# Modulated transformer block: FFN, attention plus recurrent mixer, second FFN

A Trainium2 kernel in Tile, and a series of changes to it. Each change is traced through the code, then its result is given.

Activations and weights are split into float32r high and low parts, and each product is three TensorE matmuls accumulated in PSUM banks. An FFN computes its first `direct` blocks with plain products in two halves of 512 columns (`part`, `finish`). The remaining blocks use seven products per block over sums and differences that `sums`, `differences` and `mix` prepare on ScalarE, VectorE and GpSimd. `sums` and `first_needs` are generators, stepped between matmul groups so that this preparation falls beside TensorE work. Tiles rotate through tagged slots ("t4" 22, "u" 3, "v" 2, "wh" and "wl" 4 each), and inside `tc.manual_schedule` the listed engines follow the order of the code.

## The inputs

The reference program's inputs, by name, type and shape:

~~~text
x: float32 [1, 1024, 1024]
c: float32 [1, 1024]
w_ada: float32 [1, 1024, 9216]
b_ada: float32 [1, 9216]
norm_pre: float32 [1, 3, 1024]
norm_post: float32 [1, 3, 1024]
ffn1_w_gu: float32 [1, 1024, 5632]
ffn1_w_down: float32 [1, 2816, 1024]
w_in: float32 [1, 1024, 5632]
rel_bias: float32 [1, 8, 257]
conv_w: float32 [1, 4, 1024]
conv_b: float32 [1, 1024]
lru_wa: float32 [1, 16, 64, 64]
lru_ba: float32 [1, 1024]
lru_wx: float32 [1, 16, 64, 64]
lru_bx: float32 [1, 1024]
lru_lambda: float32 [1, 1024]
w_att_o: float32 [1, 512, 1024]
w_rec_o: float32 [1, 1024, 1024]
w_out: float32 [1, 1024, 1024]
ffn2_w_gu: float32 [1, 1024, 5632]
ffn2_w_down: float32 [1, 2816, 1024]
~~~

## The kernel

This version passes the check below. Parts that the changes do not touch are left out, as marked.

~~~python
from contextlib import ExitStack
from functools import partial
from types import SimpleNamespace
import concourse.bass as bass
import concourse.tile as tile
from concourse import mybir
from concourse.masks import make_identity
from concourse._compat import with_exitstack
F32 = mybir.dt.float32
F32R = mybir.dt.float32r
BF16 = mybir.dt.bfloat16
AF = mybir.ActivationFunctionType
ALU = mybir.AluOpType
PE_ENGINE = mybir.EngineType.PE
CORE_ENGINES = {PE_ENGINE, mybir.EngineType.DVE, mybir.EngineType.Activation, mybir.EngineType.Pool}
ALL_ENGINES = {
    mybir.EngineType.PE, mybir.EngineType.DVE, mybir.EngineType.Activation, mybir.EngineType.Pool, mybir.EngineType.SP
}
PSUM = bass.MemoryType.PSUM
DRAM = bass.MemoryType.DRAM
P = 128
S = 1024
D = 1024
KB = D // P
SB = S // P
DFF = 2816
NF = DFF // P
HEADS = 8
HD = 64
AW = 512
EPS = 1e-6
NEG = -1e30
HEAD_WAIT = 13
LATE = 6
FIRST_NEEDS = (1,) * 8
L_WAIT = 11
SHARE = (3, 4, 4, 5, 5)
LEFT = 40.0
GATES = (2, 0, 2, 4)
NORM_ACT = ()
DIRECT = {0: 4, 2: 3}
KEPT_FROM = 5
FIRST_HALF = (((0, 1), (), ()), ((2, 3), (0,), ()), ((), (1, 2), ()), ((), (3,), (0, 1)), ((), (), (2, 3)))
@with_exitstack
# ... lines 45 to 51 left out
):
# ... lines 53 to 57 left out
    cpool = ctx.enter_context(tc.tile_pool(name="cpool", bufs=1))
    hpool = ctx.enter_context(tc.tile_pool(name="hpool", bufs=16))
    wpool = ctx.enter_context(tc.tile_pool(name="wpool", bufs=4))
    pool = ctx.enter_context(tc.tile_pool(name="pool", bufs=1))
    dpool = ctx.enter_context(tc.tile_pool(name="dpool", bufs=1, space=DRAM))
    cnt = [0]
    tmp = [None]
    def nm(s):
        cnt[0] += 1
        return f"{s}_{cnt[0]}"
    def t4(name, dtype=F32, shape=(P, 1024)):
        return pool.tile(list(shape), dtype, tag="t4", bufs=22, name=nm(name))
    def tu(name, dtype=F32, shape=(P, 1024)):
        return tmp[0].tile(list(shape), dtype, tag="u", bufs=3, name=nm(name))
    def tv(name, shape=(P, 512)):
        return tmp[0].tile(list(shape), F32, tag="v", bufs=2, name=nm(name))
    def small(name, n=1):
        return cpool.tile([P, n], F32, tag=f"small{n}", bufs=12 if n == 1 else 2, name=nm(name))
    ident = cpool.tile([P, P], F32, name="ident")
    make_identity(nc, ident)
    ones_r = cpool.tile([P, P], F32R, name="ones_r")
    nc.vector.tensor_scalar(ones_r, ident, 0.0, 1.0, op0=ALU.mult, op1=ALU.add)
    ones = ones_r.bitcast(F32)
    nhalf = cpool.tile([P, 1], F32, name="nhalf")
# ... lines 82 to 84 left out
    def bank(name):
        return ps[0].tile([P, 512], F32, tag="ps", bufs=nbank[0], name=nm(name))
    tr_home = ["tr"]
    def trbank(name):
        if tr_home[0] == "ps":
            return bank(name)
        return ps[0].tile([P, 512], F32, tag="tr", bufs=2, name=nm(name))
    colsA = cpool.tile([P, 104], F32, name="colsA")
    colsB = cpool.tile([P, 64], F32, name="colsB")
    def load_columns():
        rowsC = tu("rowsC", shape=(P, P))
        nc.scalar.dma_start(rowsC[0:8, :], c.rearrange("o (k p) -> (o k) p", p=P))
        rowsA = tu("rowsA", shape=(P, P))
        nc.scalar.dma_start(rowsA[0:72, :], b_ada.rearrange("o (k p) -> (o k) p", p=P))
        nc.scalar.dma_start(rowsA[72:96, :], norm_pre.rearrange("o s (k p) -> (o s k) p", p=P))
# ... lines 100 to 105 left out
    def add_columns():
        pa = column_home[0]
        nc.vector.tensor_copy(colsA[:, 8:104], pa[:, 8:104])
        nc.vector.tensor_scalar(colsA[:, 16:24], colsA[:, 16:24], 1.0, None, op0=ALU.add)
    def load_columns_b():
        rowsB = tu("rowsB", shape=(P, P))
        nc.scalar.dma_start(rowsB[0:32, :], conv_w.rearrange("o j (k p) -> (o j k) p", p=P))
        for i, v in enumerate((conv_b, lru_ba, lru_bx, lru_lambda)):
# ... lines 114 to 121 left out
    def split(raw, hi, lo, eng=None):
        nc.scalar.copy(hi, raw)
        (eng or nc.vector).tensor_tensor(lo, raw, hi.bitcast(F32), op=ALU.subtract)
    def prep(src, shape, eng=None, spare=False):
        raw = wpool.tile(shape, F32, tag="raw", bufs=3, name=nm("raw"))
# ... lines 127 to 129 left out
        else:
            hi = wpool.tile(shape, F32R, tag="wh", bufs=4, name=nm("wh"))
            lo = wpool.tile(shape, F32R, tag="wl", bufs=4, name=nm("wl"))
        split(raw, hi, lo, eng)
        return hi, lo
    def prep_cols(w, c0, rows=D, eng=None, spare=False):
        return prep(
            w[:, c0 : c0 + P].rearrange("(k p) n -> p k n", p=P), [P, rows // P, P], eng, spare
        )
    class Weights:
        def __init__(self, specs, ahead=2):
            self.specs, self.ahead, self.got = specs, ahead, {}
            self.order = list(specs)
            self.n = 0
        def fetch(self, n):
            while self.n < min(n, len(self.order)):
                k = self.order[self.n]
                self.got[k] = self.specs[k]()
                self.n += 1
        def __getitem__(self, key):
            self.fetch(self.order.index(key) + 1 + self.ahead)
            return self.got[key]
    c_act = cpool.tile([P, KB], F32, name="c_act")
    acol = [cpool.tile([P, KB], F32, name=f"acol{i}") for i in range(3)]
    scol = [cpool.tile([P, KB], F32, name=f"scol{i}") for i in range(3)]
    gtile = [None, None, None]
    raw_home = ["raw"]
    BANK = "needs a bank"
    def ada_acc(v, alloc):
        acc = alloc("acc")
        for k in range(KB):
# ... lines 161 to 164 left out
            else:
                raw = wpool.tile([P, 1024], F32, tag="raw", bufs=3, name=nm("rawa"))
# ... lines 167 to 198 left out
    first = cpool.tile([P, 2, KB], F32, name="first")
    scol[0] = first[:, 0, :]
    class FirstModulation:
        def __init__(self, j0, n, per):
            self.j0, self.n, self.per, self.tiles = j0, n, per, []
# ... lines 204 to 212 left out
        def raw(self, k):
            return self.tiles[k // self.per][:, k % self.per]
# ... lines 215 to 237 left out
    def brow(src_row):
        return bass.AP(tensor=src_row.tensor, offset=src_row.offset, ap=[[0, P], [1, D]])
    gate_d = {sub: dpool.tile([P, D], F32, name=f"gate{sub}") for sub in (1, 2)}
    def load_gate(sub):
        gtile[sub] = tmp[0].tile([P, D], F32, tag="gate", bufs=1, name=nm("gate"))
        nc.sync.dma_start(gtile[sub], gate_d[sub])
    def ada_gate(sub, res_w, alloc=tu):
# ... lines 245 to 249 left out
        g = tmp[0].tile([P, D], F32, tag="gate", bufs=1, name=nm("gate"))
        gtile[sub] = g
        bb = tu("bb")
        nc.sync.dma_start(bb, brow(b_ada[0, v * D : (v + 1) * D]))
        for h in range(2):
            sl = slice(h * 512, (h + 1) * 512)
            ah, al = (tmp[0].tile([P, 512], F32R, tag="junk", bufs=2, name=nm("acch")) for _ in range(2))
# ... lines 257 to 261 left out
            nc.vector.tensor_tensor(g[:, sl], pg, bb[:, sl], op=ALU.add)
        bb2 = tu("bb2")
        nc.sync.dma_start(bb2, brow(norm_post[0, sub]))
        nc.vector.scalar_tensor_tensor(g, g, res_w, bb2, op0=ALU.mult, op1=ALU.mult)
# ... lines 266 to 270 left out
    def bg(n=1, banks=True):
        for _ in range(n):
            while bgq and (banks or at[0] is not BANK):
                try:
                    at[0] = next(bgq[0])
                    break
                except StopIteration:
                    at[0] = None
                    bgq.pop(0)
    def bg_flush():
        while bgq:
            bg()
    def rstd_of(src, eps):
        junk = tmp[0].tile([P, D], BF16, tag="junk", bufs=2, name=nm("junk"))
        r = small("rstd")
        nc.scalar.activation(junk, src, AF.Square, scale=D ** -0.5, accum_out=r)
        nc.gpsimd.tensor_scalar(r, r, eps, None, op0=ALU.add)
        nc.gpsimd.tensor_tensor(r, r, nhalf, op=ALU.pow)
        return r
    def new_h():
        hh = [hpool.tile([P, S], F32R, tag="h", bufs=16, name=nm("hh")) for _ in range(KB)]
        hl = [hpool.tile([P, S], F32R, tag="h", bufs=16, name=nm("hl")) for _ in range(KB)]
        return hh, hl
    def lo_h(sh, k, h32, hh, hl, eng=None):
        sl = slice(sh * 512, (sh + 1) * 512)
        (eng or nc.vector).tensor_tensor(hl[k][:, sl], h32, hh[k][:, sl].bitcast(F32), op=ALU.subtract)
    whole_h = {}
    def evac_h(sub, sh, k, pt, hh, hl, on_act, with_lo=True, eng=None):
        sl = slice(sh * 512, (sh + 1) * 512)
        sc, sf = acol[sub][:, k : k + 1], scol[sub][:, k : k + 1]
        nc.scalar.activation(hh[k][:, sl], pt, AF.Identity, bias=sf, scale=sc)
        if sub == 2 and sh == 1:
            whole_h[k] = t4("whole")
            h32 = whole_h[k][:, sl]
        else:
            h32 = tv("h32")
        if on_act:
            nc.scalar.activation(h32, pt, AF.Identity, bias=sf, scale=sc)
        else:
            nc.vector.tensor_scalar(h32, pt, sc, sf, op0=ALU.mult, op1=ALU.add)
        if with_lo:
            lo_h(sh, k, h32, hh, hl, eng)
        return h32
    def make_h(sub, sh, xhs, hh, hl, ks=range(KB), on_act=(1, 0), eng=None):
        for k in ks:
            pt = trbank("pt")
            for i in range(4):
                nc.tensor.transpose(pt[:, i * P : (i + 1) * P], xhs[i][:, k * P : (k + 1) * P], ident)
            evac_h(sub, sh, k, pt, hh, hl, on_act[k % 2], eng=eng)
    class Epilogue:
        def __init__(self, sub, xin, xout, eps, make):
            self.sub, self.xin, self.xout, self.eps, self.make = sub, xin, xout, eps, make
            self.y, self.r, self.r2, self.xr = {}, {}, {}, {}
            self.ready, self.todo = [], []
        def fetch(self, sb, alloc=tu):
            if sb < SB and sb not in self.xr:
                self.xr[sb] = alloc("xr")
                nc.sync.dma_start(self.xr[sb], self.xin[sb * P : (sb + 1) * P, :])
        def push(self, sb, y):
# ... lines 330 to 337 left out
            else:
                self.norm(4)
            self.fetch(sb + 1, t4 if sb == SB - 2 else tu)
        def put(self, sb, y):
            self.fetch(sb)
            self.y[sb] = y
            self.r[sb] = rstd_of(y, self.eps)
            nc.vector.tensor_tensor(y, y, gtile[self.sub], op=ALU.mult)
        def update(self, sb):
            if sb not in self.r:
                return
            xr, y = self.xr[sb], self.y[sb]
            nc.vector.scalar_tensor_tensor(xr, y, self.r.pop(sb), xr, op0=ALU.mult, op1=ALU.add)
            nc.sync.dma_start(self.xout[sb * P : (sb + 1) * P, :], xr)
            if self.make:
                self.todo.append(sb)
        def square(self, sb):
            if sb in self.todo:
                self.todo.remove(sb)
                self.r2[sb] = rstd_of(self.xr[sb], EPS)
        def norm(self, sb):
            if sb not in self.r2:
                return
            if sb in NORM_ACT:
                nc.scalar.activation(self.y[sb], self.xr[sb], AF.Copy, scale=self.r2.pop(sb))
            else:
                nc.vector.tensor_scalar(self.y[sb], self.xr[sb], self.r2.pop(sb), None, op0=ALU.mult)
            if sb % 4 == 3:
                self.ready += [(sb // 4, k) for k in range(KB)]
        def drain(self, n, **kw):
            for _ in range(min(n, len(self.ready))):
                half, k = self.ready.pop(0)
                self.make(half, [self.y[half * 4 + i] for i in range(4)], (k,), **kw)
        def finish(self, head, wait=HEAD_WAIT):
            for i, _ in enumerate(head):
                if i >= wait or (self.ready and self.ready[0][0] == 0):
                    self.drain(1)
                if i == 0:
                    for sb in (SB - 3, SB - 2, SB - 1):
                        self.update(sb)
                    self.norm(SB - 3)
                if i == 1:
                    self.square(SB - 3)
                    self.square(SB - 2)
                if i == 2:
                    self.square(SB - 1)
                    self.norm(SB - 3)
                if i == 3:
                    self.norm(SB - 2)
                if i == 5:
                    self.norm(SB - 1)
            self.drain(KB)
        def push_last(self, sb, y, pd):
# ... lines 391 to 395 left out
            junk = [tmp[0].tile([P, D], BF16, tag="junk", bufs=2, name=nm("junk")) for _ in range(2)]
# ... lines 397 to 403 left out
            nc.vector.scalar_tensor_tensor(r, sq[0], self.eps, sq[1], op0=ALU.add, op1=ALU.add)
            nc.gpsimd.tensor_tensor(r, r, nhalf, op=ALU.pow)
            self.update(sb - 1)
            for sl in halves:
                nc.vector.scalar_tensor_tensor(xr[:, sl], y[:, sl], r, xr[:, sl], op0=ALU.mult, op1=ALU.add)
                nc.sync.dma_start(self.xout[sb * P : (sb + 1) * P, sl], xr[:, sl])
    def mm3(dst, w, kk, xhk, xlk, sh, first, last):
        sl = slice(sh * 512, (sh + 1) * 512)
        wh, wl = w
        nc.tensor.matmul(dst, wh[:, kk, :], xhk[:, sl], start=first, stop=False)
        nc.tensor.matmul(dst, wh[:, kk, :], xlk[:, sl], start=False, stop=False)
        nc.tensor.matmul(dst, wl[:, kk, :], xhk[:, sl], start=False, stop=last)
# ... lines 416 to 421 left out
    ORDER = (1, 2, 6, 5, 7, 3, 4)
    def ffn(sub, w_gu, w_down, hh, hl, xin, xout):
        w_gu, w_down = w_gu[0], w_down[0]
        act_d = dpool.tile([DFF, S], F32, name=f"act{sub}")
        act_s = dpool.tile([DFF, S], F32, name=f"acts{sub}")
        down_s = dpool.tile([DFF, D], F32, name=f"downs{sub}")
        direct = DIRECT[sub]
        h1, h2 = slice(0, 512), slice(512, 1024)
        wts, raws, acc = {}, {}, {}
        def store(fb, sh, a32):
            nc.sync.dma_start(act_d[fb * P : (fb + 1) * P, sh * 512 : (sh + 1) * 512], a32)
        def gate_mul(fb, sh, pg, pu, alloc):
            a32 = alloc("a32", shape=(P, 512))
            nc.scalar.activation(a32, pg, AF.Silu)
            nc.vector.tensor_tensor(a32, a32, pu, op=ALU.mult)
            store(fb, sh, a32)
        def load(fb, i):
# ... lines 439 to 441 left out
            shape = [P, KB, P]
            if spare or fb > direct and i == 1:
                raw = t4("sr", F32, shape)
            elif fb == 1 and sub == 0:
                raw = tu("sr", F32, shape)
            else:
                raw = wpool.tile(shape, F32, tag="raw", bufs=3, name=nm("raw"))
# ... lines 449 to 451 left out
        def cut(fb, i):
            if (fb, i) not in raws:
                return
            raw, spare = raws.pop((fb, i))
            shape = [P, KB, P]
            if spare:
                hi, lo = t4("sh", F32R, shape), t4("sl", F32R, shape)
            else:
                hi = wpool.tile(shape, F32R, tag="wh", bufs=4, name=nm("wh"))
                lo = wpool.tile(shape, F32R, tag="wl", bufs=4, name=nm("wl"))
            split(raw, hi, lo, nc.gpsimd if fb < direct and sub == 0 else nc.vector)
            wts[fb, i] = hi, lo
        def load_half(fb, i, half):
            shape = [P, KB, P]
            if half == 0:
                if fb == 2:
                    raw = t4("sr", F32, shape)
                elif fb == 1:
                    raw = tu("sr", F32, shape)
                else:
                    raw = wpool.tile(shape, F32, tag="raw", bufs=3, name=nm("raw"))
# ... lines 473 to 478 left out
        def cut_half(fb, i, half, eng):
            cut_high(fb, i, half)
            cut_low(fb, i, half)
        def cut_high(fb, i, half):
            raw, spare = raws[fb, i]
            shape = [P, KB, P]
            if half == 0:
                if spare:
                    wts[fb, i] = t4("sh", F32R, shape), t4("sl", F32R, shape)
                else:
                    wts[fb, i] = tuple(wpool.tile(shape, F32R, tag=t, bufs=4, name=nm(t)) for t in ("wh", "wl"))
            ks = slice(half * 4, half * 4 + 4)
            nc.scalar.copy(wts[fb, i][0][:, ks], raw[:, ks])
        def cut_low(fb, i, half):
            ks = slice(half * 4, half * 4 + 4)
            hi, lo = wts[fb, i]
            raw = raws[fb, i][0]
            nc.vector.tensor_tensor(lo[:, ks], raw[:, ks], hi[:, ks].bitcast(F32), op=ALU.subtract)
            if half == 1:
                raws.pop((fb, i))
        def part(fb, sh, k):
            for i in range(2):
                if k == 0:
                    acc[fb, sh, i] = bank("pj")
                mm3(acc[fb, sh, i], wts[fb, i], k, hh[k], hl[k], sh, k == 0, k == KB - 1)
        def high_first(fb, sh, k):
# ... lines 505 to 509 left out
            for m in (xh, xl):
                for i in range(2):
                    wh, wl = wts[fb, i]
                    for w in (wh, wl) if m is xh else (wh,):
                        nc.tensor.matmul(
                            acc[fb, sh, i], w[:, k, :], m, start=k == 0 and m is xh and w is wh, stop=k == KB - 1 and m is xl
                        )
        def finish(fb, sh, alloc=None):
            gate_mul(fb, sh, acc.pop((fb, sh, 0)), acc.pop((fb, sh, 1)), alloc or tv)
        def fetch_raw():
            for i in range(2):
                load(0, i)
            load(1, 0)
        def fetch(n):
            for fb in range(n):
                for i in range(2):
                    load(fb, i)
                    cut(fb, i)
        hs, dif = {}, {}
        def sums():
            recon = {}
            def whole(kk):
                if kk < 4:
                    recon[kk] = top, bot = t4("top"), t4("bot")
                    for dst, k in ((top, kk), (bot, kk + 4)):
                        nc.gpsimd.tensor_tensor(dst, hh[k].bitcast(F32), hl[k].bitcast(F32), op=ALU.add)
            def high(i, kk, s32):
                hs[i, kk] = t4("hs", F32R, (P, 2, 512))
                nc.scalar.copy(hs[i, kk][:, 0], s32)
            def low(i, kk, s32):
                t = hs[i, kk]
                nc.vector.tensor_tensor(t[:, 1], s32, t[:, 0].bitcast(F32), op=ALU.subtract)
            if sub == 2:
                for kk in range(4):
                    top, bot = whole_h.pop(kk), whole_h.pop(kk + 4)
                    w_, x_, y_, z_ = top[:, h1], top[:, h2], bot[:, h1], bot[:, h2]
                    s1, s2 = tv("hsum"), tv("hsum")
                    for dst, k in ((w_, kk), (y_, kk + 4)):
                        nc.vector.tensor_tensor(dst, hh[k][:, h1].bitcast(F32), hl[k][:, h1].bitcast(F32), op=ALU.add)
                    nc.vector.tensor_tensor(s1, x_, w_, op=ALU.subtract)
                    high(5, kk, s1)
                    yield
                    nc.vector.tensor_tensor(s2, z_, s1, op=ALU.subtract)
                    high(6, kk, s2)
                    nc.vector.tensor_tensor(z_, z_, x_, op=ALU.subtract)
                    dif[kk] = z_
                    nc.vector.tensor_tensor(y_, y_, s2, op=ALU.subtract)
                    high(4, kk, y_)
                    yield
                    low(5, kk, s1)
                    low(6, kk, s2)
                    low(4, kk, y_)
                    yield
                return
            whole(0)
            yield
            for kk in range(4):
                top, bot = recon.pop(kk)
                w_, x_, y_, z_ = top[:, h1], top[:, h2], bot[:, h1], bot[:, h2]
                s1, s2 = tv("hsum"), tv("hsum")
                nc.vector.tensor_tensor(s1, x_, w_, op=ALU.subtract)
                high(5, kk, s1)
                whole(kk + 1)
                nc.vector.tensor_tensor(s2, z_, s1, op=ALU.subtract)
                high(6, kk, s2)
                yield
                low(5, kk, s1)
                nc.vector.tensor_tensor(y_, y_, s2, op=ALU.subtract)
                high(4, kk, y_)
                yield
                low(6, kk, s2)
                nc.vector.tensor_tensor(z_, z_, x_, op=ALU.subtract)
                yield
                low(4, kk, y_)
                dif[kk] = z_
                yield
        def differences(kk):
            nc.scalar.copy(hh[kk][:, h2], dif[kk])
            nc.vector.tensor_tensor(hl[kk][:, h2], dif[kk], hh[kk][:, h2].bitcast(F32), op=ALU.subtract)
        summing = sums()
        def sum_step(n=1):
            for _ in range(n):
                next(summing, None)
        def moving(i, kk):
            if i in (4, 5, 6):
                t = hs[i, kk]
                return t[:, 0], t[:, 1]
            k, sl = {1: (kk, h1), 2: (kk + 4, h1), 3: (kk + 4, h2), 7: (kk, h2)}[i]
            return hh[k][:, sl], hl[k][:, sl]
        mixed, first_sum = {}, {}
        first_of = [None]
        def mix(fb, i):
            if fb >= NF:
                return
            g, u = raws[fb, 0][0], raws[fb, 1][0]
            a, b, c, e = g[:, :4], g[:, 4:], u[:, :4], u[:, 4:]
            def pool(out, p, q, op):
                nc.gpsimd.tensor_tensor(out, p, q, op=op)
            if i == 1:
                s1 = first_sum[fb] = tv("wsum", shape=(P, 4, P))
                pool(s1, c, e, ALU.add)
                pool(c, a, c, ALU.subtract)
            s1 = first_sum[fb]
            src = {1: a, 2: b, 6: a, 5: s1, 7: c, 3: b, 4: e}[i]
            if i == 6:
                pool(a, s1, a, ALU.subtract)
            tag = ("wh", "wl")[ORDER.index(i) % 2]
            t = wpool.tile([P, 2, 4, P], F32R, tag=tag, bufs=4, name=nm("wm"))
            nc.scalar.copy(t[:, 0], src)
            nc.vector.tensor_tensor(t[:, 1], src, t[:, 0].bitcast(F32), op=ALU.subtract)
            if i == 6:
                pool(b, b, a, ALU.subtract)
            mixed[fb, i] = t
        def product(fb, i, dst, first, last):
            t = mixed.pop((fb, i))
            for kk in range(4):
                xh, xl = moving(i, kk)
# ... lines 627 to 629 left out
        def block(fb, after):
            act, uv, pp = t4("act"), (tu if sub == 2 else t4)("mixes"), tu("pp", shape=(P, 512))
            low, upp, u, v = act[:, h1], act[:, h2], uv[:, h1], uv[:, h2]
            chain, b2 = bank("psX"), bank("psY")
            def vec(out, p, q, op=ALU.add):
                nc.vector.tensor_tensor(out, p, q, op=op)
            def run(i, dst, first):
                product(fb, i, dst, first, True)
# ... lines 638 to 641 left out
            vec(u, b2, u)
            nc.scalar.activation(low, u, AF.Silu)
            after(2)
            run(6, chain, False)
# ... lines 646 to 659 left out
            run(4, chain, False)
            vec(low, low, chain, ALU.mult)
            after(4)
            nc.sync.dma_start(act_d[fb * P : (fb + 1) * P, :], act)
            if fb % 2 == 0:
                first_of[0] = act
            elif fb - 1 >= direct:
                kept[fb - 1, fb] = first_of[0], act
        def head():
            for fb in range(2):
                for k in range(KB):
                    part(fb, 0, k)
                    yield
                finish(fb, 0)
            load(2, 0)
            load(2, 1)
            for k in range(KB):
                yield
                part(0, 1, k)
            finish(0, 1, tu)
            cut(2, 0)
            cut(2, 1)
            for k in range(KB):
                part(1, 1, k)
                sum_step()
            finish(1, 1, tu)
        def up_phase(started):
            for fb in range(started, direct):
                for i in range(2):
                    load(fb, i)
                    cut(fb, i)
            for i in range(2):
                load(direct, i)
            mixed_first = 0
            for fb in range(started, direct):
                for k in range(KB):
                    part(fb, 0, k)
                    sum_step()
                    if sub == 2 and k > 2 and mixed_first < 4:
                        mix(direct, ORDER[mixed_first])
                        mixed_first += 1
                finish(fb, 0)
            def first_needs():
                sum_step(100)
                for i in ORDER[:4]:
                    if (direct, i) not in mixed:
                        mix(direct, i)
                        yield
                for kk in range(4):
                    differences(kk)
                    yield
                for i in ORDER[4:]:
                    mix(direct, i)
                    yield
            needs = first_needs()
            for fb in range(started, direct):
                for k in range(KB):
                    part(fb, 1, k)
                    if fb == direct - 1 and k < (4 if sub == 2 else len(FIRST_NEEDS)):
                        for _ in range(FIRST_NEEDS[k]):
                            next(needs)
                finish(fb, 1)
            for _ in needs:
                pass
            load(direct + 1, 0)
            load(direct + 1, 1)
            for fb in range(direct, NF):
                def after(i):
                    mix(fb + 1, i)
                    next(jobs, None)
                    if i == 3:
                        if next(early, BANK) is BANK and sub == 0:
                            raw_home[0] = "u"
                            bg(1)
# ... lines 734 to 738 left out
                for i in range(2):
                    raws.pop((fb + 1, i), None)
                    load(fb + 2, i)
            ready[0] = NF
        PAIRS = NF // 2
        STREAM = (1, 2, 6, 5, 7, 3, 4)
# ... lines 745 to 749 left out
        def rows(t, fb):
            return t[fb * P : (fb + 1) * P, :]
        kept = {}
        def pair_load(j, weights):
            if not weights and (2 * j, 2 * j + 1) in kept:
                return kept.pop((2 * j, 2 * j + 1))
            src = w_down if weights else act_d
            top, bot = t4("top"), t4("bot")
            nc.sync.dma_start(top, rows(src, 2 * j))
            nc.sync.dma_start(bot, rows(src, 2 * j + 1))
            return top, bot
        def pair_steps(j, weights, top, bot):
            t1, t2, b1, b2 = top[:, h1], top[:, h2], bot[:, h1], bot[:, h2]
            add, sub_ = ALU.add, ALU.subtract
            if weights:
                return (t1, t2, t1, sub_), (t2, b2, t2, sub_), (b2, b2, t1, sub_), (b1, b1, b2, sub_)
            return (b2, t2, b2, add), (t2, t1, t2, sub_), (t1, b2, t1, sub_), (b1, b1, t1, sub_)
        def all_sums():
            reload_ = [j for j in range(PAIRS) if 2 * j < direct]
            todo = [(j, True) for j in range(PAIRS)]
            for n, j in enumerate(reload_):
# ... lines 771 to 773 left out
            def step(hurry=False):
                nonlocal n
                n += 1
                while ending and (hurry or ending[0][0] + 2 <= n):
                    _, dst, j, tiles = ending.pop(0)
                    for k in range(2):
                        nc.scalar.dma_start(rows(dst, 2 * j + k), tiles[k])
                if todo and not loaded and not ending:
                    loaded.append((*todo[0], *pair_load(*todo.pop(0))))
            step()
            yield
            yield
            while todo or loaded or later:
                if later and ready[0] > 2 * later[0] + 1:
                    j = later.pop(0)
                    job = j, False, *pair_load(j, False)
                elif loaded:
                    job = loaded.pop()
                else:
                    step()
                    yield
                    continue
                for o, p, q, op in pair_steps(*job):
                    nc.gpsimd.tensor_tensor(o, p, q, op=op)
                    step()
                    yield
# ... lines 800 to 802 left out
        class Units:
            def __init__(self):
                self.order = [(p, j) for p in STREAM for j in range(PAIRS)]
                last, self.order = self.order[-PAIRS:], self.order[:-PAIRS]
                for n, unit in enumerate(last[KEPT_FROM:]):
                    self.order.insert(len(self.order) - 2 * PAIRS + 2 + n * 2, unit)
                self.order += last[:KEPT_FROM]
                self.n, self.loaded, self.got, self.raws = 0, 0, {}, {}
            def load(self, n):
                while self.loaded < min(n, len(self.order)):
# ... lines 813 to 815 left out
                    else:
                        raw = wpool.tile([P, 2, 512], F32, tag="raw", bufs=3, name=nm("rawd"))
                    for o, (t, k, half) in enumerate((act_of[p], down_of[p])):
                        nc.sync.dma_start(raw[:, o], rows(t, 2 * j + k)[:, (h1, h2)[half]])
                    self.raws[p, j] = raw
                    self.loaded += 1
            def fetch(self, n):
                self.load(n)
                while self.n < min(n, len(self.order)):
                    p, j = self.order[self.n]
                    raw = self.raws.pop((p, j))
                    if p == STREAM[-1] and j >= KEPT_FROM:
                        hi, lo = t4("dh", F32R, (P, 2, 512)), t4("dl", F32R, (P, 2, 512))
                    else:
                        hi, lo = (wpool.tile([P, 2, 512], F32R, tag=t, bufs=4, name=nm("dh")) for t in ("wh", "wl"))
# ... lines 831 to 833 left out
            def take(self, p, j, ahead):
                n = self.order.index((p, j)) + 1
                self.load(n + ahead + (2 if p in STREAM[:3] else 0))
                self.fetch(n + ahead)
                return self.got.pop((p, j))
# ... lines 839 to 852 left out
            def copy(sb, sl, src):
                if sb not in yacc:
                    yacc[sb] = t4("yacc")
                nc.scalar.copy(yacc[sb][:, sl], src)
            def add(sb, sl, src):
                nc.vector.tensor_tensor(yacc[sb][:, sl], yacc[sb][:, sl], src, op=ALU.add)
# ... lines 859 to 927 left out
        def run(make, next_phase=None, started=0):
            with tc.manual_schedule(engines=CORE_ENGINES):
                up_phase(started)
                down_phase(make, next_phase)
# ... lines 932 to 935 left out
    C_Q, C_K, C_V, C_XR, C_YR, C_GA, C_GR = 0, 512, 1024, 1536, 2560, 3584, 4608
    lru = {}
    def lru_constants():
        lam = colsB[:, 56:64]
        def col(n):
            return cpool.tile([P, KB], F32, name=f"sp_{n}")
# ... lines 942 to 966 left out
    def mixer_constants():
        yield from load_columns_b()
        yield from lru_constants()
        yield
    def lru_phase(hh, hl, tail):
        rec_h, rec_l = [], []
        def gate_w(b):
            raw = wpool.tile([P, 2, P], F32, tag="raw", bufs=3, name=nm("rawg"))
# ... lines 975 to 978 left out
            hi = wpool.tile([P, 2, P], F32R, tag="wh", bufs=4, name=nm("gh"))
            lo = wpool.tile([P, 2, P], F32R, tag="wl", bufs=4, name=nm("gl"))
# ... lines 981 to 991 left out
        def conv(b, st):
# ... lines 993 to 999 left out
            for sh in range(2):
                sl = slice(sh * 512, (sh + 1) * 512)
                h = tmp[0].tile([P, 512], F32R, tag="v", bufs=2, name=nm("xch"))
                l = tmp[0].tile([P, 512], F32R, tag="junk", bufs=2, name=nm("xcl"))
# ... lines 1004 to 1007 left out
        def yr_part(b, sh, pj, st):
            sl = slice(sh * 512, (sh + 1) * 512)
            if sh == 0:
                st["y"] = t4("y") if b < 2 else tmp[0].tile([P, S], F32, tag="gate", bufs=1, name=nm("y"))
# ... lines 1012 to 1099 left out
        def gate(n):
            tg = tu("tg")
            for sh, pj in enumerate(proj(wts["gr", n], hh, hl)):
                nc.scalar.activation(tg[:, sh * 512 : (sh + 1) * 512], pj, AF.Tanh, scale=0.5)
            return tg
# ... lines 1105 to 1117 left out
    def att_phase(hh, hl, wts0, tg_dram, n_ga):
        att_h, att_l = [], []
        with (
            tc.tile_pool(name="psM", bufs=1, space=PSUM) as psM,
            tc.tile_pool(name="psS", bufs=1, space=PSUM) as psS,
            tc.tile_pool(name="psT", bufs=1, space=PSUM) as psT,
            tc.tile_pool(name="psV", bufs=2, space=PSUM) as psV,
            tc.tile_pool(name="tmpB", bufs=1) as tmpB,
        ):
# ... lines 1127 to 1130 left out
            def v_w(half, i):
                c0 = C_V + half * 256
                return prep(
                    w_in[i * 512 : (i + 1) * 512, c0 : c0 + 256].rearrange("(k p) n -> p k n", p=P), [P, 4, 256], nc.gpsimd
                )
            specs = {("v", 0, 0): partial(v_w, 0, 0), ("v", 0, 1): partial(v_w, 0, 1)}
            def spec_qk(p):
                specs["q", p] = partial(prep_cols, w_in, C_Q + p * P, eng=nc.gpsimd)
                specs["k", p] = partial(prep_cols, w_in, C_K + p * P, eng=nc.gpsimd)
            def spec_ga(n):
                specs["ga", n] = partial(prep_cols, w_in, C_GA + n * P, eng=nc.gpsimd)
# ... lines 1142 to 1219 left out
            def g_att(n):
                for sh in range(2):
                    pj = yield from pproj(wts["ga", n], sh)
                    tg = tmp[0].tile([P, 512], F32, tag="v", bufs=1, name=nm("tga"))
# ... lines 1224 to 1227 left out
            def vslice(p, h, kb):
                off = ((kb % 2) * 2 + p % 2) * 256 + h * P
                return vts[p // 2][kb // 2][:, off : off + P]
            bws, pvs, atts = {}, {}, {}
            def load_bias(head):
                bw = tmp[0].tile([P, 640], F32, tag="bw", bufs=2, name=nm("bw"))
# ... lines 1234 to 1239 left out
            def window(qb):
                kb0 = max(0, qb - 4)
                return kb0, (qb - kb0 + 1)
            def scores(u):
# ... lines 1244 to 1252 left out
                sc = psS.tile([P, 2, 512], F32, tag="sc", name=nm("sc"))
                qs = qt[h][:, qb * P : (qb + 1) * P]
                pe = tmp[0].tile([P, 640], F32, tag="pe", bufs=2, name=nm("pe"))
# ... lines 1256 to 1276 left out
            def probs_t(u, pe):
                kb0, nk = window(u[2])
                w = nk * P
                pt = psT.tile([P, 1024], F32, tag="pt", name=nm("ptr"))
                for i in range(nk):
                    nc.tensor.transpose(pt[:, i * P : (i + 1) * P], pe[:, i * P : (i + 1) * P], ident)
                tt = tmp[0].tile([P, 5, 2, P], F32R, tag="tt", bufs=2, name=nm("tt"))
# ... lines 1284 to 1288 left out
            def values(u, tt):
                p, h, qb = u
                kb0, nk = window(qb)
                if qb % 2 == 0:
                    pvs[0] = psV.tile([P, 2, 2, P], F32, tag="pv", name=nm("pvo"))
# ... lines 1294 to 1302 left out
                if qb % 2 == 1:
# ... lines 1304 to 1306 left out
                    o32 = tmp[0].tile([P, 2, P], F32, tag="o32", bufs=1, name=nm("o32"))
# ... lines 1308 to 1321 left out
            def weight_of(p):
                return sum({"qk": 96.0, "v": 96.0, "ga": 48.0}[k] for k, _ in plan[p])
# ... lines 1324 to 1340 left out
                def drain():
                    nonlocal gen, credit
                    while gen is not None:
                        fill(1.0)
                    credit = 0.0
                def begin(p):
                    nonlocal gen, rate
                    gen = filler(p)
                    tot = sum(SHARE[window(b)[1] - 1] for b in range(SB)) * 2 - SHARE[4]
                    rate = (weight_of(p) - (LEFT if p == 3 else 0.0)) / tot
# ... lines 1351 to 1430 left out
        def put(sb, dh, po):
            if dh == 0:
                ys[sb] = t4("y")
            nc.scalar.copy(ys[sb][:, dh * 512 : (dh + 1) * 512], po)
# ... lines 1435 to 1471 left out
    relrep = dpool.tile([HEADS, P * 767], F32, name="relrep")
    def skew_bias_rows():
        for h in range(HEADS):
            row = rel_rows[h : h + 1, :]
            src = bass.AP(tensor=row.tensor, offset=row.offset, ap=[[0, P], [1, 767]])
            nc.sync.dma_start(relrep[h : h + 1, :].rearrange("o (r t) -> (o r) t", t=767), src)
    def startup(f1, hh, hl):
# ... lines 1479 to 1481 left out
        def load_x(sbs):
            for sb in sbs:
                xt[sb] = t4("x0")
                nc.sync.dma_start(xt[sb], x[sb * P : (sb + 1) * P, :])
        def load_w(half, fbs):
            for fb in fbs:
                for i in range(2):
                    f1.load_half(fb, i, half)
        rs = {}
        def mean_x(sb):
            rs[sb] = rstd_of(xt[sb], EPS)
        def norm_x(sb, on_act=False):
            if on_act:
                nc.scalar.activation(xt[sb], xt[sb], AF.Copy, scale=rs[sb])
            else:
                nc.vector.tensor_scalar(xt[sb], xt[sb], rs[sb], None, op0=ALU.mult)
        tp = {}
        def trans(sh, k):
            pt = trbank("pt")
            for i in range(4):
                nc.tensor.transpose(pt[:, i * P : (i + 1) * P], xt[sh * 4 + i][:, k * P : (k + 1) * P], ident)
            tp[sh, k] = pt
        def h_act(sh, k, on_act=True):
            return evac_h(0, sh, k, tp.pop((sh, k)), hh, hl, on_act, False)
        def h_lo(sh, k, h32):
            lo_h(sh, k, h32, hh, hl)
        def h_all(sh, k, on_act=True):
            h_lo(sh, k, h_act(sh, k, on_act))
        def modulate(st):
            pc = trbank("pc")
            st.columns(pc, 0, 2)
            st.set(pc, 0, 2)
        def cuts(fb, half):
            for i in range(2):
                f1.cut_half(fb, i, half, nc.vector)
        def ch(j):
            return slice(j * P, (j + 1) * P)
        cols = {}
        def columns(st, j):
            pc = cols[st, j] = trbank("pc")
            st.columns(pc, j, j + 1)
        def setting(st, j):
            st.set(cols.pop((st, j)), j, j + 1)
# ... lines 1525 to 1539 left out
        def warming(sb, n):
            for _ in range(n):
                nc.tensor.matmul(warm, ident, xt[sb][:, 0:512], start=True, stop=True)
# ... lines 1543 to 1562 left out
        f1.high_first(0, 0, 1)
        s2.load()
        load_w(1, (0, 1, 2))
        cuts(1, 0)
        f1.part(1, 0, 0)
        s1.sum(0, 1)
        cuts(2, 0)
        f1.part(1, 0, 1)
        f1.part(2, 0, 0)
        f1.part(2, 0, 1)
        s1.sum(1, KB, ch(0))
        columns(s1, 0)
        trans(0, 2)
        s1.sum(1, 2, ch(1))
        setting(s1, 0)
        h = h_act(0, 2)
        s1.sum(2, 5, ch(1))
        h_lo(0, 2, h)
        s1.sum(5, KB, ch(1))
        f1.high_first(0, 0, 2)
        f1.part(1, 0, 2)
        columns(s1, 1)
        trans(0, 3)
        s3.load()
        load_x(range(4, 8))
        s2.sum(0, 1)
        setting(s1, 1)
        h = h_act(0, 3)
        s2.sum(1, 3)
        h_lo(0, 3, h)
        f1.part(2, 0, 2)
        f1.high_first(0, 0, 3)
        f1.part(1, 0, 3)
        s2.sum(3, 6)
        s2.sum(6, KB, ch(0))
        f1.part(2, 0, 3)
        columns(s2, 0)
        trans(0, 4)
        for fb in range(3):
            for i in range(2):
                f1.cut_high(fb, i, 1)
        f1.cut_low(0, 0, 1)
        setting(s2, 0)
        h = h_act(0, 4)
        f1.cut_low(0, 1, 1)
        s2.sum(6, KB, ch(1))
        h_lo(0, 4, h)
        f1.high_first(0, 0, 4)
        columns(s2, 1)
        trans(0, 5)
        f1.cut_low(1, 0, 1)
        f1.cut_low(1, 1, 1)
        f1.part(1, 0, 4)
        setting(s2, 1)
        h = h_act(0, 5)
        f1.cut_low(2, 0, 1)
# ... lines 1619 to 1655 left out
        trans(1, 1)
        f1.finish(0, 0, tu)
        h_lo(1, 1, h_act(1, 1, True))
        trans(1, 2)
        for k in range(KB):
# ... lines 1661 to 1663 left out
            if k < 2:
                f1.finish(k + 1, 0, tu)
            if k + 3 < KB:
                trans(1, k + 3)
        f1.finish(0, 1)
        for fb in (1, 2):
            for k in range(KB):
                f1.part(fb, 1, k)
                f1.sum_step()
            f1.finish(fb, 1)
    x1 = dpool.tile([S, D], F32, name="x1")
    x2 = dpool.tile([S, D], F32, name="x2")
    early = mixer_constants()
    with tc.tile_pool(name="psA", bufs=1, space=PSUM) as psA, tc.tile_pool(name="tmpA", bufs=1) as tmpA:
        ps[0], tmp[0] = psA, tmpA
        with tc.manual_schedule(engines=ALL_ENGINES):
            hh, hl = new_h()
            f1 = ffn(0, ffn1_w_gu, ffn1_w_down, hh, hl, x, out if upto == 1 else x1)
            startup(f1, hh, hl)
# ... lines 1683 to 1691 left out
        part = dpool.tile([D, S], F32, name="part")
        tg_dram = dpool.tile([D, S], F32, name="tg_dram")
# ... lines 1694 to 1697 left out
    with tc.tile_pool(name="psB", bufs=1, space=PSUM) as psB, tc.tile_pool(name="tmpC", bufs=1) as tmpC:
# ... lines 1699 to 1707 left out
_INS = ['x', 'c', 'w_ada', 'b_ada', 'norm_pre', 'norm_post', 'ffn1_w_gu', 'ffn1_w_down', 'w_in', 'rel_rows',
        'conv_w', 'conv_b', 'lru_wa', 'lru_ba', 'lru_wx', 'lru_bx', 'lru_lambda', 'w_att_o', 'w_rec_o',
        'w_out', 'ffn2_w_gu', 'ffn2_w_down']
_OUTS = [((1, 1024, 1024), 'float32')]
def _layout(inputs):
    import numpy as _np
    d = {k: _np.ascontiguousarray(v) for k, v in inputs.items()}
    rb = d.pop("rel_bias")[0]
    far = _np.repeat(rb[:, 256:257], 512, axis=1)
    d["rel_rows"] = _np.ascontiguousarray(_np.concatenate([far, rb[:, 255:0:-1]], axis=1))
    return d
def kernel(**inputs):
# ... lines 1720 to 1727 left out
    for name in _INS:
        a = data[name]
        arrays[f"in_{name}_dram"] = a
        args.append(nc.dram_tensor(f"in_{name}_dram", a.shape, _mybir.dt.from_np(a.dtype), kind="ExternalInput").ap())
    for i, (shape, dtype) in enumerate(_OUTS):
        dt = _mybir.dt.from_np(_np.dtype(dtype))
        args.append(nc.dram_tensor(f"out_{i}_dram", shape, dt, kind="ExternalOutput").ap())
    with _tile.TileContext(nc) as tc:
        kernel_body(tc, *args)
    r = _run(nc, [arrays], core_ids=[0])
    got = tuple(r.results[0][f"out_{i}_dram"] for i in range(len(_OUTS)))
    return got[0]
~~~

## The check

Each version is built for the chip and then run in the instruction-level simulator with its race detector on. The run must end, and the outputs must be finite and agree with the reference within bounds. A version can fail by a data race (a PSUM bank conflict among them), a semaphore race, a deadlock, NaN or inf, wrong values, a read of memory that it has not written, or a refusal by the build. The simulator fills memory that was never written with NaN and refuses most reads of bytes that still belong to an earlier tile. Tile gives a tile its slot at its first write; tiles of one tag take their slots in the order in which the code first writes them, while other ready work may be reordered; a deadlock over slots is found when the kernel is built.

## Change 1, to the kernel above

~~~diff
--- before.py
+++ after.py
@@ -32,7 +32,6 @@
 NEG = -1e30
 HEAD_WAIT = 13
 LATE = 6
-FIRST_NEEDS = (1,) * 8
 L_WAIT = 11
 SHARE = (3, 4, 4, 5, 5)
 LEFT = 40.0
@@ -299,7 +298,7 @@
         sl = slice(sh * 512, (sh + 1) * 512)
         sc, sf = acol[sub][:, k : k + 1], scol[sub][:, k : k + 1]
         nc.scalar.activation(hh[k][:, sl], pt, AF.Identity, bias=sf, scale=sc)
-        if sub == 2 and sh == 1:
+        if sub != 1 and sh == 1:
             whole_h[k] = t4("whole")
             h32 = whole_h[k][:, sl]
         else:
@@ -527,61 +526,31 @@
                     cut(fb, i)
         hs, dif = {}, {}
         def sums():
-            recon = {}
-            def whole(kk):
-                if kk < 4:
-                    recon[kk] = top, bot = t4("top"), t4("bot")
-                    for dst, k in ((top, kk), (bot, kk + 4)):
-                        nc.gpsimd.tensor_tensor(dst, hh[k].bitcast(F32), hl[k].bitcast(F32), op=ALU.add)
             def high(i, kk, s32):
                 hs[i, kk] = t4("hs", F32R, (P, 2, 512))
                 nc.scalar.copy(hs[i, kk][:, 0], s32)
             def low(i, kk, s32):
                 t = hs[i, kk]
                 nc.vector.tensor_tensor(t[:, 1], s32, t[:, 0].bitcast(F32), op=ALU.subtract)
-            if sub == 2:
-                for kk in range(4):
-                    top, bot = whole_h.pop(kk), whole_h.pop(kk + 4)
-                    w_, x_, y_, z_ = top[:, h1], top[:, h2], bot[:, h1], bot[:, h2]
-                    s1, s2 = tv("hsum"), tv("hsum")
-                    for dst, k in ((w_, kk), (y_, kk + 4)):
-                        nc.vector.tensor_tensor(dst, hh[k][:, h1].bitcast(F32), hl[k][:, h1].bitcast(F32), op=ALU.add)
-                    nc.vector.tensor_tensor(s1, x_, w_, op=ALU.subtract)
-                    high(5, kk, s1)
-                    yield
-                    nc.vector.tensor_tensor(s2, z_, s1, op=ALU.subtract)
-                    high(6, kk, s2)
-                    nc.vector.tensor_tensor(z_, z_, x_, op=ALU.subtract)
-                    dif[kk] = z_
-                    nc.vector.tensor_tensor(y_, y_, s2, op=ALU.subtract)
-                    high(4, kk, y_)
-                    yield
-                    low(5, kk, s1)
-                    low(6, kk, s2)
-                    low(4, kk, y_)
-                    yield
-                return
-            whole(0)
-            yield
             for kk in range(4):
-                top, bot = recon.pop(kk)
+                top, bot = whole_h.pop(kk), whole_h.pop(kk + 4)
                 w_, x_, y_, z_ = top[:, h1], top[:, h2], bot[:, h1], bot[:, h2]
                 s1, s2 = tv("hsum"), tv("hsum")
+                for dst, k in ((w_, kk), (y_, kk + 4)):
+                    nc.vector.tensor_tensor(dst, hh[k][:, h1].bitcast(F32), hl[k][:, h1].bitcast(F32), op=ALU.add)
                 nc.vector.tensor_tensor(s1, x_, w_, op=ALU.subtract)
                 high(5, kk, s1)
-                whole(kk + 1)
+                yield
                 nc.vector.tensor_tensor(s2, z_, s1, op=ALU.subtract)
                 high(6, kk, s2)
-                yield
-                low(5, kk, s1)
+                nc.vector.tensor_tensor(z_, z_, x_, op=ALU.subtract)
+                dif[kk] = z_
                 nc.vector.tensor_tensor(y_, y_, s2, op=ALU.subtract)
                 high(4, kk, y_)
                 yield
+                low(5, kk, s1)
                 low(6, kk, s2)
-                nc.vector.tensor_tensor(z_, z_, x_, op=ALU.subtract)
-                yield
                 low(4, kk, y_)
-                dif[kk] = z_
                 yield
         def differences(kk):
             nc.scalar.copy(hh[kk][:, h2], dif[kk])
@@ -695,7 +664,7 @@
                 for k in range(KB):
                     part(fb, 0, k)
                     sum_step()
-                    if sub == 2 and k > 2 and mixed_first < 4:
+                    if k > 2 and mixed_first < 4:
                         mix(direct, ORDER[mixed_first])
                         mixed_first += 1
                 finish(fb, 0)
@@ -715,9 +684,8 @@
             for fb in range(started, direct):
                 for k in range(KB):
                     part(fb, 1, k)
-                    if fb == direct - 1 and k < (4 if sub == 2 else len(FIRST_NEEDS)):
-                        for _ in range(FIRST_NEEDS[k]):
-                            next(needs)
+                    if fb == direct - 1 and k < 4:
+                        next(needs)
                 finish(fb, 1)
             for _ in needs:
                 pass
@@ -1670,7 +1638,7 @@
             for k in range(KB):
                 f1.part(fb, 1, k)
                 f1.sum_step()
-            f1.finish(fb, 1)
+            f1.finish(fb, 1, tu)
     x1 = dpool.tile([S, D], F32, name="x1")
     x2 = dpool.tile([S, D], F32, name="x2")
     early = mixer_constants()
~~~

The change makes the first FFN keep its second-half h32 in whole_h and run the sums, early mixing and differences schedule of the last FFN, and moves two a32 tiles to tag "u". Two things are to be checked: whether tag "t4" has slots for eight whole tiles during startup, and whether s1 and s2 keep their "v" slots until low reads them across f1.finish.

The printed `t4` takers of startup are eight `t4("x0")`, block 2's two `t4("sr", F32, shape)` raws, and the four `sh` and `sl` tiles of the one block that the four "wh" and four "wl" slots cannot also carry. With eight `whole` tiles that makes 22 of `bufs=22` before anything is returned. `trans` and `cut_low` read x0 and the raws for the last time above the `sum_step` loop, which leaves 12. Each kk then adds three `hs` and ends the reads of one `top`: 12 + 4 × 2 = 20.

`sums` yields three times per kk, so block 1's eight steps stop it at the second yield of kk = 2. s1 and s2 then hold both "v" slots, with `low(5, kk, s1)` and `low(6, kk, s2)` still ahead. `f1.finish(fb, 1, tu)` takes a32 from "u", where earlier a32 tiles wait only for their own `store`. Step nine, after `f1.part(2, 1, 0)`, runs both reads. By block 2's finish all twelve yields are spent, so the slots are kept and returned in order.

Verdict: it passes the check.

Result: the version passed the check.

## Change 2, on top of change 1

~~~diff
--- before.py
+++ after.py
@@ -1638,7 +1638,7 @@
             for k in range(KB):
                 f1.part(fb, 1, k)
                 f1.sum_step()
-            f1.finish(fb, 1, tu)
+            f1.finish(fb, 1)
     x1 = dpool.tile([S, D], F32, name="x1")
     x2 = dpool.tile([S, D], F32, name="x2")
     early = mixer_constants()
~~~

The change lets f1.finish(fb, 1) in the last startup loop take its a32 from the default tv, tag "v", instead of tu. Two things are to be checked: whether store has read a32 before a later "v" tile takes its slot, and whether a "v" slot can come free for a32 given the point at which sums is suspended with s1 and s2.

`gate_mul` writes a32 with `nc.scalar.activation(a32, pg, AF.Silu)`, multiplies it on VectorE, then `store` reads it by DMA. A later "v" tile gets that slot only after all three accessors, so the store is safe.

`sums` yields three times per kk. Block 1 of the loop makes eight steps, 3 + 3 + 2, so `f1.finish(1, 1)` meets the generator at the second yield of kk = 2. Step seven wrote s1 and step eight wrote s2, which fills both "v" slots. Their last reads, `low(5, kk, s1)` and `low(6, kk, s2)`, belong to step nine, called after `f1.part(2, 1, 0)`.

So Silu waits for a slot that a `low` must release. Both `low` calls are VectorE work behind `nc.vector.tensor_tensor(a32, a32, pu, op=ALU.mult)` in the order kept by `tc.manual_schedule(engines=ALL_ENGINES)`, and the Trainium skill's page "PSUM — Partial Sum Buffer" calls that queue strict FIFO. The multiply waits for Silu. Two slots, three tiles: the circle is closed and the build deadlocks.

Verdict: it deadlocks.

Result: the version deadlocked.

~~~text
DeadlockException: Deadlock detected!
Tile raw_216_1258 (needed by I-1259, InstDMACopy from kernel.py::449) is waiting for a slot of tag 'raw' of pool 'wpool' (bufs=3); all of that tag's slots are held by raw_179_962, raw_180_964, raw_195_1108.
Tile a32_150_857 (needed by I-858, InstActivation from kernel.py::434) is waiting for a slot of tag 'v' of pool 'tmpA' (bufs=2); all of that tag's slots are held by hsum_145_837, hsum_146_838.
Tile pj_189_1037 (needed by I-1038, InstMatmult from kernel.py::412) is waiting for a slot of tag 'ps' of pool 'psA' (bufs=6); all of that tag's slots are held by pj_133_759, pj_134_763, pj_151_861, pj_152_865, pj_181_966, pj_182_970.
If the tiles on a line above must be live at the same time, raise bufs= for their tag or give some of them another tag.
  line 1703, in kernel: with _tile.TileContext(nc) as tc:
~~~

## Change 3, to the kernel above

~~~diff
--- before.py
+++ after.py
@@ -715,9 +715,8 @@
             for fb in range(started, direct):
                 for k in range(KB):
                     part(fb, 1, k)
-                    if fb == direct - 1 and k < (4 if sub == 2 else len(FIRST_NEEDS)):
-                        for _ in range(FIRST_NEEDS[k]):
-                            next(needs)
+                    if fb == direct - 1 and k < 4:
+                        next(needs)
                 finish(fb, 1)
             for _ in needs:
                 pass
~~~

The change advances needs once after each of the first four parts of the last direct block for both FFNs, leaving the remaining steps until after finish(fb, 1). Two things are to be checked: whether every differences(kk) write to hh and hl falls after the parts that read the old h2 and before product reads it, and whether wsum gives up its "v" slot before finish needs one.

`differences(kk)` overwrites `hh[kk][:, h2]` and `hl[kk][:, h2]`; the old values are read by `part(fb, 1, k)` with k = kk. In the first FFN `mixed` is empty, so the four `next(needs)` run `sum_step(100)` and mixes 1, 2, 6 and 5. All four differences then run in `for _ in needs`, after `part(3, 1, 7)`. In the last FFN those mixes were made at k = 3 to 6 of the first pass, so `differences(k)` directly follows `part(2, 1, k)` of the last direct block. The tracked write-after-read makes each overwrite wait for those matmuls. `product` reads the new half through `moving(7, kk)` in `block`, below the `for _ in needs` loop, so each write falls between its readers.

`mix` writes wsum when `i == 1` and reads it last when `i == 5`. In the first FFN that spans k = 0 to 3, ahead of `finish(3, 1)`; in the last it ends at k = 6, ahead of `finish(fb, 0)`. The generator has eleven or seven yields, so four `next` calls never exhaust it, and a32 finds its slot.

Verdict: it passes the check.

Result: the version passed the check.

## Change 4, on top of change 1

~~~diff
--- before.py
+++ after.py
@@ -548,9 +548,11 @@
                 nc.vector.tensor_tensor(y_, y_, s2, op=ALU.subtract)
                 high(4, kk, y_)
                 yield
-                low(5, kk, s1)
                 low(6, kk, s2)
+                nc.vector.tensor_tensor(z_, z_, x_, op=ALU.subtract)
+                yield
                 low(4, kk, y_)
+                dif[kk] = z_
                 yield
         def differences(kk):
             nc.scalar.copy(hh[kk][:, h2], dif[kk])
~~~

The change edits the end of the loop in sums, taking out low(5, kk, s1) and adding another subtraction of x_ from z_, a yield and an assignment of dif[kk]. Two things are to be checked: whether dif[kk] holds the single difference of z_ and x_ when differences reads it, and whether both halves of hs[5, kk] are written before moving(5, kk) hands them to product.

`nc.vector.tensor_tensor(z_, z_, x_, op=ALU.subtract)` now stands twice per kk, and `dif[kk]` is the same view, so `differences` would read z − 2x. `high(5, kk, s1)` fills only `[:, 0]` of `hs[5, kk]`; the removed `low` wrote `[:, 1]`, which `moving(5, kk)` hands out unwritten. Both faults need a run, and the build comes first.

The build meets the added yield: four per kk. In the last FFN `head` makes eight steps, finishing kk = 0 and 1. In `up_phase`, block 2's steps at k = 0 to 3 finish kk = 2, and at k = 3 `mix(direct, 1)` puts wsum in one of two "v" slots. At k = 4 s1 of kk = 3 takes the other. At k = 5 `nc.vector.tensor_tensor(s2, z_, s1, op=ALU.subtract)` needs a third.

That subtraction itself reads s1. wsum is last read by mix 5 at k = 6, partly on VectorE, whose queue the Trainium skill's page "PSUM — Partial Sum Buffer" calls strict FIFO. s2 waits for wsum, wsum for mix 5, mix 5 behind s2: a deadlock.

Verdict: it deadlocks.

Result: the version deadlocked.

~~~text
DeadlockException: Deadlock detected!
Tile raw_2320_13378 (needed by I-13379, InstDMACopy from kernel.py::449) is waiting for a slot of tag 'raw' of pool 'wpool' (bufs=3); all of that tag's slots are held by raw_2274_13054, raw_2275_13056, raw_2300_13234.
Tile hsum_2286_13114 (needed by I-13129, InstTensorTensor from kernel.py::544) is waiting for a slot of tag 'v' of pool 'tmpC' (bufs=2); all of that tag's slots are held by hsum_2285_13113, wsum_2283_13101.
If the tiles on a line above must be live at the same time, raise bufs= for their tag or give some of them another tag.
  line 1705, in kernel: with _tile.TileContext(nc) as tc:
~~~

## Change 5, on top of change 1

~~~diff
--- before.py
+++ after.py
@@ -32,6 +32,7 @@
 NEG = -1e30
 HEAD_WAIT = 13
 LATE = 6
+FIRST_NEEDS = (1,) * 8
 L_WAIT = 11
 SHARE = (3, 4, 4, 5, 5)
 LEFT = 40.0
@@ -1638,7 +1639,7 @@
             for k in range(KB):
                 f1.part(fb, 1, k)
                 f1.sum_step()
-            f1.finish(fb, 1, tu)
+            f1.finish(fb, 1)
     x1 = dpool.tile([S, D], F32, name="x1")
     x2 = dpool.tile([S, D], F32, name="x2")
     early = mixer_constants()
~~~

The change defines the constant FIRST_NEEDS again and lets f1.finish(fb, 1) in the last startup loop take a32 from the default tv instead of tu. Two things are to be checked: whether gate_mul can obtain a "v" slot for a32 without waiting on reads of s1 or s2 that come later in the code, and whether next(needs) still runs the steps that up_phase requires.

With no third argument `finish` passes `alloc or tv`, so `gate_mul` asks tag "v", `bufs=2`, for a32. Before `f1.finish(1, 1)` the loop has called `f1.sum_step()` eight times. At three yields per kk that is all of kk = 0 and 1 and two thirds of kk = 2. There s1 and s2 are both written, while `low(5, kk, s1)` and `low(6, kk, s2)` wait for the ninth step, one `f1.part(2, 1, 0)` further down.

The Silu that first writes a32 therefore waits for a `low`. Each `low` is a VectorE instruction placed after `nc.vector.tensor_tensor(a32, a32, pu, op=ALU.mult)`; `ALL_ENGINES` puts DVE under the manual order, and the Trainium skill's page "PSUM — Partial Sum Buffer" gives VectorE a strict FIFO queue. The multiply needs the Silu, the Silu needs a slot, and the slot needs a `low` behind the multiply.

`up_phase` tests `k < 4` and calls `next(needs)` without the constant. Those calls run the four `differences`, and `for _ in needs` runs mixes 7, 3 and 4, so this place holds. The build still deadlocks on "v".

Verdict: it deadlocks.

Result: the version deadlocked.

~~~text
DeadlockException: Deadlock detected!
Tile raw_216_1258 (needed by I-1259, InstDMACopy from kernel.py::450) is waiting for a slot of tag 'raw' of pool 'wpool' (bufs=3); all of that tag's slots are held by raw_179_962, raw_180_964, raw_195_1108.
Tile a32_150_857 (needed by I-858, InstActivation from kernel.py::435) is waiting for a slot of tag 'v' of pool 'tmpA' (bufs=2); all of that tag's slots are held by hsum_145_837, hsum_146_838.
Tile pj_189_1037 (needed by I-1038, InstMatmult from kernel.py::413) is waiting for a slot of tag 'ps' of pool 'psA' (bufs=6); all of that tag's slots are held by pj_133_759, pj_134_763, pj_151_861, pj_152_865, pj_181_966, pj_182_970.
If the tiles on a line above must be live at the same time, raise bufs= for their tag or give some of them another tag.
  line 1704, in kernel: with _tile.TileContext(nc) as tc:
~~~
